# A change to a kernel

A Trainium2 kernel in Tile. Each change is traced through the code before it is run; then its result is given, and at the end why.

## The inputs

From the reference program:

~~~python
D_MODEL = 1024
BATCH = 1
SEQ = 512
DEPTH = 1
EPS = 1e-6
D_FF = 2816
FFN_RES_WEIGHT = 0.5
CONV_DIM = D_MODEL
CONV_K = 3
GLA_HEADS = 4
GLA_DK = D_MODEL // 2 // GLA_HEADS
GLA_DV = D_MODEL // GLA_HEADS
GLA_QK = GLA_HEADS * GLA_DK
GLA_V = GLA_HEADS * GLA_DV
GATE_RANK = 16
GATE_TAU = 16.0
CHUNK = 64
IN_SIZES = (CONV_DIM, CONV_DIM, CONV_DIM, GLA_QK, GLA_QK, GLA_V, GATE_RANK, GLA_V, D_MODEL, D_MODEL)
IN_COLS = sum(IN_SIZES)
SPLIT_POINTS = tuple(int(s) for s in np.cumsum(IN_SIZES)[:-1])
GRID_W = 64
NA_HEADS = 8
NA_HEAD_DIM = 64
NA_WIDTH = NA_HEADS * NA_HEAD_DIM
NA_ROWS = 8
NA_COLS = 16
RET_HEADS = 4
RET_QK_DIM = 64
RET_V_DIM = 2 * RET_QK_DIM
RET_QK_WIDTH = RET_HEADS * RET_QK_DIM
RET_V_WIDTH = RET_HEADS * RET_V_DIM
RET_CHUNK = 128
ROPE_BASE = 10000.0
MIX_WIDTH = NA_WIDTH + RET_V_WIDTH
IN_WIDTH = 3 * NA_WIDTH + 2 * RET_QK_WIDTH + 2 * RET_V_WIDTH
D_FF_2 = 4 * D_MODEL
NEG = -1e30
F32 = jnp.float32
_drawn_inputs = setup_inputs
def setup_inputs(seed=0):
    out = dict(first_inputs(seed))
    for name, value in second_inputs(seed + 1).items():
        if name != "x":
            out[name + "_2"] = value
    return out
def setup_inputs(seed=0):
    import zlib
    import numpy as np
    out = dict(_drawn_inputs(seed))
    spreads = {}
    factors = {'norm_ffn1_g': 3.689,
     'gate_b': 3.791,
     'gla_norm_g': 8.0,
     'norm_ffn2_g': 6.05,
     'na_rpb_2': 127.178,
     'ret_norm_gain_2': 18.836,
     'norm_mix_2': 3.119,
     'norm_mlp_2': 9.711,
     'norm_final_2': 19.085}
    for name, (base, spread) in spreads.items():
        noise = np.random.default_rng([zlib.crc32(name.encode()), seed]).standard_normal(out[name].shape)
        drawn = base * np.exp(spread * noise) if base else spread * noise
        out[name] = __import__('jax').numpy.asarray(drawn.astype(out[name].dtype))
    for name, factor in factors.items():
        out[name] = (out[name] * factor).astype(out[name].dtype)
    return out
~~~

## The kernel

This version passes the check below. Parts that the changes do not touch are left out, as marked.

~~~python
from collections import deque
from contextlib import ExitStack
import numpy as np
import concourse.bass as bass
import concourse.tile as tile
from concourse import mybir
from concourse._compat import with_exitstack
F32 = mybir.dt.float32
F32R = mybir.dt.float32r
I32 = mybir.dt.int32
AF = mybir.ActivationFunctionType
ALU = mybir.AluOpType
AX = mybir.AxisListType
P = 128
S = 512
D = 1024
KD = 8
DFF = 2816
KF = 22
DFF2 = 4096
# ... lines 21 to 26 stand in the diff
C_GB, C_RG, C_DEC, C_N = 88, 92, 96, 104
class Group:
    def __init__(self, w, kt, ops, evac, tok=False, pre=None):
        self.w, self.kt, self.ops, self.evac = w, kt, ops, evac
# ... lines 31 to 36 stand in the diff
        nc = self.nc = tc.nc
        self.const = ctx.enter_context(tc.tile_pool(name="const", bufs=1))
# ... lines 39 to 52 stand in the diff
        a = self.big.tile(list(shape), dt, tag=f"s{s}", name=f"s{s}")
        self.slot_of[id(a)] = (s, a)
        return a
    def drop(self, *tiles):
        for a in tiles:
            s, _ = self.slot_of.pop(id(a))
            self.free_slots.append(s)
    def sm(self, n, tag, dt=F32):
        return self.small.tile([P, n], dt, tag=tag, name=tag)
    def acc(self):
        return self.ps.tile([P, S], F32, tag="acc", name="acc")
    def ma(self):
# ... lines 65 to 80 stand in the diff
        raw = self.wp.tile([P, 1024], F32, tag="raw", name="raw")
        self.nc.sync.dma_start(
            out=raw[:, :nk * wide].rearrange("p (k n) -> p k n", k=nk), in_=g.w[:, k0:k0 + nk, :]
        )
        return raw
    def split_w(self, c, raw):
        g, k0, nk = c
        n = nk * (512 if g.tok else P * len(g.ops))
        hi = self.wp.tile([P, 1024], F32R, tag="hi", name="hi")
        lo = self.wp.tile([P, 1024], F32R, tag="lo", name="lo")
# ... lines 91 to 93 left out
    def run(self):
# ... lines 95 to 97 left out
        for i, (g, k0, nk) in enumerate(chunks):
# ... lines 99 to 109 left out
            for kk in range(nk):
                k = k0 + kk
                st, sp = k == 0, k == g.kt - 1
# ... lines 113 to 121 left out
                else:
                    for m, op in enumerate(g.ops):
                        xh, xl = op[k]
                        o = (kk * len(g.ops) + m) * P
                        wh, wl = hi[:, o:o + P], lo[:, o:o + P]
# ... lines 127 to 134 stand in the diff
            self.pump()
    def col(self, name, m):
        c = GAIN[name] + m
        return self.cst[:, c:c + 1]
    def split(self, src, scale=None):
        nc = self.nc
        hi, lo = self.t(F32R), self.t(F32R)
# ... lines 142 to 148 left out
    def square_sum(self, total, src, scale=1.0):
# ... lines 150 to 154 left out
        sq = self.t()
        nc.scalar.activation(sq, src, AF.Square, scale=scale)
# ... lines 157 to 165 left out
        for _ in range(3):
# ... lines 167 to 169 left out
    def col_sums(self, ps, c0, total):
        for b in range(4):
            a = total[:, b * P:b * P + P]
            self.nc.tensor.matmul(ps[:, c0 + b:c0 + b + 1], lhsT=a, rhs=self.ones[:, 0:1], start=True, stop=True)
    def row(self, y):
        nc = self.nc
        dg = self.t()
        nc.vector.tensor_tensor(
            dg.rearrange("p (b j) -> p b j", b=4),
            self.ident.unsqueeze(1).to_broadcast([P, 4, P]),
            y.unsqueeze(2).to_broadcast([P, 4, P]), ALU.mult,
        )
        return dg
    def spread(self, dg):
        nc = self.nc
        ps = self.ma()
        nc.tensor.matmul(ps, lhsT=self.ones, rhs=dg, start=True, stop=True)
        self.drop(dg)
        r = self.t()
# ... lines 189 to 195 stand in the diff
        m = self.sm(4, "nm")
        y = self.sm(4, "ny")
        self.nc.vector.tensor_scalar(m, ps[:, 0:4], 1.0 / D, EPS, ALU.mult, ALU.add)
        if mode == "twice":
# ... lines 200 to 204 left out
        if mode == "twice":
# ... lines 206 to 210 left out
            v.tensor_scalar(m3, m2[:, 4:8], 1.0, EPS, ALU.mult, ALU.add)
            self.rsqrt(z, m3)
            s = self.sm(4, "ns")
            v.tensor_tensor(s, z, y, ALU.mult)
# ... lines 215 to 227 stand in the diff
    def gate_up(j):
        def evac(ps):
            c.finish(box["gen"])
            r = box["R"]
# ... lines 232 to 244 left out
        def evac(ps):
            for i in range(2):
                m = 2 * g + i
                nc.vector.scalar_tensor_tensor(x[m], ps[i], 0.5, x[m], ALU.mult, ALU.add)
                if g == 3 and i == 0:
                    for j in range(KF):
                        c.drop(*h[j])
                after(m)
# ... lines 253 to 257 left out
class Next:
    def __init__(self, c, x, gain, mode="plain"):
        self.c, self.x, self.gain, self.mode = c, x, gain, mode
        self.xs, self.box, self.tot = {}, {}, [None, None]
    def __call__(self, m):
        c = self.c
        if self.gain is not None:
            g = c.gfm[:, m:m + 1] if self.mode == "twice" else c.col(self.gain, m)
            self.xs[m] = c.split(self.x[m], g)
        self.tot[0] = c.square_sum(self.tot[0], self.x[m])
# ... lines 268 to 276 stand in the diff
    q, k, v, on, cs, os_, m1, ms, cf = {}, {}, {}, {}, {}, {}, {}, {}, {}
    gl = {}
    B64 = lambda a: a.rearrange("p (n c) -> p n c", c=64)
    wide = lambda a: a.unsqueeze(2).to_broadcast([P, 8, 64])
    def qk(g):
        def evac(ps):
            c.finish(box["gen"])
            for i in range(2):
                dst, j, scale = (q, 2 * g + i, P ** -0.5) if g < 2 else (k, 2 * g - 4 + i, 1.0)
                dst[j] = c.t()
                nc.vector.scalar_tensor_tensor(dst[j], ps[i], scale, box["R"], ALU.mult, ALU.mult)
        return evac
    def glr(ps):
        gl["lr"] = c.t()
        nc.vector.tensor_tensor(gl["lr"], ps[0], box["R"], ALU.mult)
    def values(g):
        def evac(ps):
            for b in range(4):
# ... lines 295 to 302 stand in the diff
        one = c.ones[:, 0:1]
# ... lines 304 to 310 stand in the diff
            gb = c.cst[:, C_GB + h:C_GB + h + 1]
            a_.activation(e, ps, AF.Abs, bias=gb)
# ... lines 313 to 338 stand in the diff
            st[h, 0] = None
            o[h] = (c.t(), c.t())
        def part_a(h, pr):
            qr, kr, ks, qi, dec = prep[h]
# ... lines 343 to 348 left out
            kt = c.t(shape=(P, P))
            a_.activation(kt, ps[:, P:2 * P], AF.Copy)
            live[h, pr] = (sc, kt)
        def part_b(h, pr):
            sc, kt = live[h, pr]
            dec = prep[h][4]
# ... lines 355 to 371 left out
        def part_c(h, pr):
# ... lines 373 to 387 left out
            for d in range(2):
                a_.activation(o[h][d][:, pr * P:pr * P + P], ps[:, P * d:P * d + P], AF.Copy)
            for ch in (2 * pr, 2 * pr + 1):
                s = st.pop((h, ch))
                if s is not None:
# ... lines 393 to 446 stand in the diff
            a, y = c.t(), c.t()
            nc.vector.tensor_tensor(a, ps[0], r, ALU.mult)
            nc.vector.tensor_tensor(a, ps[1], a, ALU.mult)
# ... lines 450 to 457 left out
    def conv_out(g):
        def evac(ps):
            for i in range(2):
                m = 2 * g + i
                nc.vector.tensor_tensor(cf[m], ps[i], cf[m], ALU.mult)
                cs[m] = c.split(cf[m])
                c.drop(cf[m])
# ... lines 465 to 472 stand in the diff
            nc.vector.tensor_tensor(s, ps[1], s, ALU.mult)
            m1[j] = s
            if j == KD - 1:
                for m in range(KD):
                    c.drop(*cs[m])
# ... lines 478 to 483 stand in the diff
                nc.vector.tensor_tensor(s, ps[i], box["R"], ALU.mult)
                nc.scalar.activation(s, s, AF.Silu)
                nc.gpsimd.tensor_tensor(s, s, on[m], ALU.mult)
                c.drop(on[m])
                os_[m] = c.split(s)
                c.drop(s)
        return evac
    def merge_gla(j):
        def evac(ps):
            s = c.t()
            nc.vector.tensor_tensor(s, ps[0], box["R"], ALU.mult)
# ... lines 495 to 505 left out
        def evac(ps):
            for i in range(2):
                m = 2 * g + i
                nc.vector.tensor_tensor(x[m], ps[i], x[m], ALU.add)
                if m == KD - 1:
                    for j in range(KD):
                        c.drop(*ms[j])
                after(m)
# ... lines 514 to 519 left out
        c.plan.append(Group(w_v[g], KD, [xs], values(g), tok=True))
# ... lines 521 to 524 left out
    for j in range(KD):
        c.plan.append(Group(w[next(it)], KD, [xs, cs], merge_conv(j)))
    for g in range(4):
        c.plan.append(Group(w[next(it)], KD, [xs, xs], gate_o(g)))
    for j in range(KD):
# ... lines 530 to 684 stand in the diff
            sc = 1.0 if kind == "q" else 0.125
            v_.scalar_tensor_tensor(a, ps[0], sc, box["S"], ALU.mult, ALU.mult)
            v_.scalar_tensor_tensor(b, ps[1], sc, box["S"], ALU.mult, ALU.mult)
            p_.tensor_tensor(t, a, cos, ALU.mult)
            p_.tensor_tensor(u, b, sin, ALU.mult)
            v_.tensor_tensor(t, t, u, ALU.subtract)
            p_.tensor_tensor(a, a, sin, ALU.mult)
            p_.tensor_tensor(u, b, cos, ALU.mult)
            v_.tensor_tensor(a, a, u, ALU.add)
# ... lines 694 to 761 stand in the diff
            if j == 3:
                v_.tensor_tensor(sd, ps, lo, ALU.mult)
            elif j:
                v_.tensor_tensor(sd[:, 0:n], ps[:, 0:n], lo[:, 384 - n:384], ALU.mult)
# ... lines 766 to 768 left out
        def part_b(h, j):
            if j == 0:
                outs[h] = c.mc()
            sd = sds.pop((h, j))
            nc.tensor.matmul(outs[h], lhsT=rv[j][:, h * P:h * P + P], rhs=sd, start=j == 0, stop=j == 3)
# ... lines 774 to 820 stand in the diff
                m = 2 * g + i
                v_.tensor_tensor(x[m], ps[i], x[m], ALU.add)
                if m == KD - 1:
                    for j in range(KD):
# ... lines 825 to 839 stand in the diff
    nc = c.nc
    xs, box = src.xs, src.box
    HT = DFF2 // P // 2
    for half in range(2):
        h = {}
        def up(g, h=h, half=half):
            def evac(ps):
# ... lines 847 to 849 left out
                    nc.vector.tensor_tensor(z, ps[i], box["R"], ALU.mult)
# ... lines 851 to 859 left out
            def evac(ps):
                for i in range(2):
                    m = 2 * g + i
                    nc.vector.tensor_tensor(x[m], ps[i], x[m], ALU.add)
                    if g == 3 and i == 0:
                        for j in range(HT):
                            c.drop(*h[j])
                    if half == 1:
                        after(m)
# ... lines 869 to 877 left out
):
# ... lines 879 to 881 left out
    c.cst = c.const.tile([P, C_N], F32, name="cst")
    c.ident = c.const.tile([P, P], F32, name="ident")
    c.ones = c.const.tile([P, P], F32, name="ones")
    c.mask = c.const.tile([P, P], I32, name="mask")
# ... lines 886 to 891 stand in the diff
    x = {}
    for m in range(KD):
        x[m] = c.t()
        nc.sync.dma_start(out=x[m], in_=xt[m])
    nc.scalar.dma_start(out=c.ident, in_=ident)
    nc.scalar.dma_start(out=c.mask, in_=mask)
# ... lines 898 to 903 stand in the diff
        nc.gpsimd.memset(t, 0.0)
    nc.vector.tensor_tensor(c.gfm, c.cst[:, GAIN["gf"]:GAIN["gf"] + 8], c.cst[:, GAIN["gm2"]:GAIN["gm2"] + 8], ALU.mult)
# ... lines 906 to 925 left out
def _pack(w, cols, wide=256, rows=None):
    k = w.shape[0] // P
    g = len(cols) // wide
    return np.ascontiguousarray(w[:, cols].reshape(k, P, g, wide).transpose(2, 1, 0, 3))
def _tiles(*starts):
    return np.concatenate([np.arange(s, s + P) for s in starts])
def _layout(i):
# ... lines 933 to 936 left out
    dec = np.concatenate([f["ret_decay_fwd_2"][0], f["ret_decay_bwd_2"][0]])
# ... lines 938 to 948 left out
    nm = np.zeros((P, 7, 16), np.float32)
# ... lines 950 to 958 left out
    wide = np.zeros((8, 15, 63 + 16), np.float32)
# ... lines 960 to 968 left out
    a["cos"] = np.tile(np.cos(ang).T, (4, 1))
    a["sin"] = np.tile(np.sin(ang).T, (4, 1))
# ... lines 971 to 976 left out
    cb, cc, cu, q, k, v, lr, r, ga, gb = np.cumsum([0, D, D, D, 512, 512, D, 16, D, D]).tolist()
# ... lines 978 to 988 left out
    a["mix_w"] = np.concatenate(parts)
    a["mix_v"] = _pack(w, np.arange(v, v + D), 512)
    lrw = np.zeros((D, P), np.float32)
    lrw[:, :16] = w[:, lr:lr + 16]
# ... lines 993 to 1001 stand in the diff
    return {n: np.ascontiguousarray(v) for n, v in a.items()}
_INS = [
    "xt", "cst", "ident", "mask", "nmask", "gwu", "rpbw", "cos", "sin", "dist", "f1_gu", "f1_dn", "mix_w",
    "mix_v", "mix_glr", "f2_gu", "f2_dn", "at_w", "at_rv", "at_out", "up", "dn",
]
_OUT = ((KD, P, S), "float32")
def kernel(**inputs):
# ... lines 1009 to 1013 left out
    for name in _INS:
        arr = laid[name]
        arrays[f"in_{name}_dram"] = arr
        args.append(nc.dram_tensor(f"in_{name}_dram", arr.shape, mybir.dt.from_np(arr.dtype), kind="ExternalInput").ap())
    args.append(nc.dram_tensor("out_0_dram", _OUT[0], mybir.dt.from_np(np.dtype(_OUT[1])), kind="ExternalOutput").ap())
# ... lines 1019 to 1022 left out
~~~

## The check

Each version is built for the chip and then run in the instruction-level simulator with its race detector on. The run must end, and the outputs must be finite and agree with the reference within bounds. A version can fail by a data race, a semaphore race, a deadlock, NaN or inf, wrong values, a read of memory that it has not written, or a refusal by the build. The simulator fills memory that was never written with NaN and refuses most reads of bytes that still belong to an earlier tile. Tile gives a tile its slot at its first write; tiles of one tag take their slots in the order in which the code first writes them, while other ready work may be reordered; a deadlock over slots is found when the kernel is built. The race detector takes semaphore waits and drains, with what follows from them, as order. Queue order serves between TensorE's matmuls and transposes, except in the row-tile case below; on another engine it does not order a compute instruction's write after an earlier compute instruction's read, whatever the distance. It also counts as data races, when nothing orders them, two engines on one PSUM bank and 32-partition quadrant, reads included; two matmuls from different row tiles of one tiling mode into one bank and quadrant; and two Pool instructions in which different Q7 cores both read or both write the same 16 partitions, the cores being counted from each operand's start partition. A wait on an engine's compute instruction covers its earlier compute instructions. Most reads of SBUF or PSUM bytes last written under another tensor's name are refused, padding included.

## Change 1, to the kernel above

~~~diff
--- before.py
+++ after.py
@@ -21,6 +21,7 @@
 EPS = 1e-6
 MAGIC = float(0x5F3759DF)
 NSLOT = 78
+RET_STEP, NA_FIRST, NA_STEP, NA_HALF = 2, 8, 1.3, 25
 GAIN = {
     n: i * 8 for i, n in enumerate(["g1", "gm", "g3", "gf", "gm2", "gp", "gl", "gn", "cw0", "cw1", "cw2"])
 }
@@ -31,6 +32,14 @@
         self.tok, self.pre = tok, pre
         step = 2 if tok else 4
         self.chunks = [(k, min(step, kt - k)) for k in range(0, kt, step)]
+def timeline(events):
+    events = sorted(events, key=lambda e: e[0])
+    now = 0
+    for at, f in events:
+        while now < at:
+            now += 1
+            yield
+        f()
 class Core:
     def __init__(self, ctx, tc):
         self.tc = tc
@@ -39,14 +48,14 @@
         self.big = ctx.enter_context(tc.tile_pool(name="big", bufs=1))
         self.small = ctx.enter_context(tc.tile_pool(name="small", bufs=4))
         self.wp = ctx.enter_context(tc.tile_pool(name="wp", bufs=3))
-        self.ps = ctx.enter_context(tc.tile_pool(name="ps", bufs=5, space=bass.MemoryType.PSUM))
+        self.ps = ctx.enter_context(tc.tile_pool(name="ps", bufs=4, space=bass.MemoryType.PSUM))
         self.pm = ctx.enter_context(tc.tile_pool(name="pm", bufs=2, space=bass.MemoryType.PSUM))
-        self.po = ctx.enter_context(tc.tile_pool(name="po", bufs=1, space=bass.MemoryType.PSUM))
+        self.po = ctx.enter_context(tc.tile_pool(name="po", bufs=2, space=bass.MemoryType.PSUM))
         self.free_slots = deque(range(NSLOT))
         self.slot_of = {}
         self.low = NSLOT
         self.plan = []
-        self.side = deque()
+        self.side = []
     def t(self, dt=F32, shape=(P, S)):
         s = self.free_slots.popleft()
         self.low = min(self.low, len(self.free_slots))
@@ -65,16 +74,18 @@
         return self.pm.tile([P, S], F32, tag="ma", name="ma")
     def mc(self):
         return self.po.tile([P, S], F32, tag="mc", name="mc")
-    def pump(self, n=1):
-        while n and self.side:
+    def pump(self):
+        for gen in list(self.side):
             try:
-                next(self.side[0])
-                n -= 1
+                next(gen)
             except StopIteration:
-                self.side.popleft()
+                self.side.remove(gen)
+    def spawn(self, gen):
+        self.side.append(gen)
+        return gen
     def finish(self, gen):
         while gen in self.side:
-            self.pump(1)
+            self.pump()
     def load(self, c):
         g, k0, nk = c
         wide = 512 if g.tok else P * len(g.ops)
@@ -127,8 +138,7 @@
                         nc.tensor.matmul(g.acc[m], lhsT=wh, rhs=xh, start=st, stop=False)
                         nc.tensor.matmul(g.acc[m], lhsT=wh, rhs=xl, start=False, stop=False)
                         nc.tensor.matmul(g.acc[m], lhsT=wl, rhs=xh, start=False, stop=sp)
-                    if kk % 2 == 1 or k == g.kt - 1:
-                        self.pump()
+                    self.pump()
             if k0 + nk == g.kt:
                 g.evac(g.acc)
         while self.side:
@@ -189,7 +199,8 @@
         nc.scalar.activation(r, ps, AF.Copy)
         return r
     def norm(self, box, totals, mode="plain"):
-        yield
+        for _ in range(4):
+            yield
         ps = self.ma()
         for n, a in enumerate(totals):
             self.col_sums(ps, 4 * n, a)
@@ -215,13 +226,32 @@
             box["s"] = s
         dg = self.row(y)
         dg2 = self.row(s) if mode == "twice" else None
-        yield
+        for _ in range(3):
+            yield
         box["R"] = self.spread(dg)
         if dg2 is not None:
             box["S"] = self.spread(dg2)
-def next_input(c, src, m, gain, xs, tot):
-    xs[m] = c.split(src, c.col(gain, m))
-    tot[0] = c.square_sum(tot[0], src)
+def log_decay(c):
+    v_, a_ = c.nc.vector, c.nc.scalar
+    z = c.cst[:, C_DEC:C_DEC + 8]
+    y, w2, t, u = (c.sm(8, f"lg{i}") for i in range(4))
+    a_.activation(y, z, AF.Exp)
+    v_.tensor_scalar(t, y, -1.0, 2.0, ALU.mult, ALU.add)
+    v_.reciprocal(t, t)
+    v_.tensor_tensor(t, t, y, ALU.mult)
+    v_.tensor_tensor(w2, t, t, ALU.mult)
+    v_.tensor_scalar(u, w2, 1.0 / 19, 1.0 / 17, ALU.mult, ALU.add)
+    for n in (15, 13, 11, 9, 7, 5, 3, 1):
+        v_.tensor_tensor(u, u, w2, ALU.mult)
+        v_.tensor_scalar(u, u, 1.0 / n, None, ALU.add)
+    v_.tensor_tensor(u, u, t, ALU.mult)
+    v_.tensor_scalar(c.lg, u, -2.0, None, ALU.mult)
+    v_.tensor_scalar(t, y, -1.0, 1.0, ALU.mult, ALU.add)
+    a_.activation(w2, t, AF.Ln)
+    near = c.sm(8, "lgi", I32)
+    v_.tensor_scalar(near, y, 0.5, None, ALU.is_gt)
+    v_.copy_predicated(c.lg, near, w2)
+    v_.tensor_scalar(c.nlg, c.lg, -1.0, None, ALU.mult)
 def plan_swiglu(c, w_gu, w_down, x, xs, box, gain, after):
     nc = c.nc
     h = {}
@@ -268,9 +298,7 @@
         if self.mode == "twice":
             self.tot[1] = c.square_sum(self.tot[1], self.x[m], c.col("gf", m))
         if m == KD - 1:
-            gen = c.norm(self.box, [a for a in self.tot if a is not None], self.mode)
-            self.box["gen"] = gen
-            c.side.append(gen)
+            self.box["gen"] = c.spawn(c.norm(self.box, [a for a in self.tot if a is not None], self.mode))
 def plan_mixer(c, w, w_v, w_glr, x, src, gwu, after):
     nc = c.nc
     xs, box = src.xs, src.box
@@ -295,8 +323,7 @@
                 v[b, g] = c.t()
                 nc.scalar.activation(v[b, g], ps[b], AF.Copy, scale=box["y"][:, b:b + 1])
             if g == 1:
-                gl["gen"] = gla()
-                c.side.append(gl["gen"])
+                gl["gen"] = c.spawn(gla())
         return evac
     def gla():
         v_, a_, p_ = nc.vector, nc.scalar, nc.gpsimd
@@ -304,7 +331,7 @@
         units = [(h, pr) for h in range(4) for pr in range(4)]
         st, live, prep, o = {}, {}, {}, {}
         ysum = c.sm(16, "gm")
-        def prepare(h):
+        def prep1(h):
             ps = c.ma()
             nc.tensor.matmul(ps, lhsT=gwu[:, h * P:h * P + P], rhs=gl["lr"][0:16, :], start=True, stop=True)
             z, e = c.t(), c.t()
@@ -313,26 +340,28 @@
             v_.tensor_scalar(z, ps, gb, 0.0, ALU.add, ALU.min)
             a_.activation(e, e, AF.Exp, scale=-1.0)
             a_.activation(e, e, AF.Ln, bias=one)
-            yield
-            v_.tensor_tensor(z, z, e, ALU.subtract)
-            b = e
+            prep[h] = (z, e)
+        def prep2(h):
+            z, b = prep[h]
+            v_.tensor_tensor(z, z, b, ALU.subtract)
             v_.tensor_tensor_scan(b, c.reset, z, 0.0, ALU.mult, ALU.add)
             b3 = B64(b)
             ref, last = b3[:, :, 31], b3[:, :, 63]
             er, dec = c.sm(8, "er"), c.sm(8, "dec")
+            v_.tensor_tensor(B64(z), b3, wide(ref), ALU.subtract)
+            ep, em = c.t(), c.t()
             a_.activation(er, ref, AF.Exp, scale=1.0 / 16)
             a_.activation(dec, last, AF.Exp, scale=1.0 / 16)
-            ep, em = c.t(), c.t()
-            v_.tensor_tensor(B64(z), b3, wide(ref), ALU.subtract)
             a_.activation(ep, z, AF.Exp, scale=1.0 / 16)
             a_.activation(em, z, AF.Exp, scale=-1.0 / 16)
-            yield
             v_.tensor_tensor(B64(z), wide(last), b3, ALU.subtract)
             a_.activation(z, z, AF.Exp, scale=1.0 / 16)
+            prep[h] = (ep, em, z, b, er, dec)
+        def prep3(h):
+            ep, em, z, qi, er, dec = prep[h]
             p_.tensor_tensor(ep, ep, q[h], ALU.mult)
             v_.tensor_tensor(em, em, k[h], ALU.mult)
             v_.tensor_tensor(z, z, k[h], ALU.mult)
-            qi = b
             v_.tensor_tensor(B64(qi), B64(ep), wide(er), ALU.mult)
             c.drop(q[h], k[h])
             prep[h] = (ep, em, z, qi, dec)
@@ -393,54 +422,51 @@
                     c.drop(s)
             if pr == 3:
                 c.drop(*prep[h][:4])
-                tot = c.square_sum(None, o[h][0])
-                tot = c.square_sum(tot, o[h][1])
-                yield
-                yield
-                pt = c.ma()
-                c.col_sums(pt, 0, tot)
-                c.drop(tot)
-                v_.tensor_scalar(ysum[:, 4 * h:4 * h + 4], pt[:, 0:4], 1.0 / 256, EPS, ALU.mult, ALU.add)
-        nc.scalar.preload_act_table_set("natural_log_exp_and_others")
-        pend = deque()
-        for h in range(5):
-            if h < 4:
-                for _ in prepare(h):
-                    yield
-                    if pend:
-                        for f in pend.popleft():
-                            yield from f()
-                yield
-            if h < 4:
-                for pr in range(4):
-                    part_a(h, pr)
-                    yield
-                    part_b(h, pr)
-                    yield
-                    pend.append([lambda h=h, pr=pr: part_c(h, pr)])
-                    if len(pend) > 1 or pr == 3:
-                        for f in pend.popleft():
-                            yield from f()
-        while pend:
-            for f in pend.popleft():
-                yield
-                yield from f()
-        for b in range(4):
-            for g in range(2):
-                c.drop(v[b, g])
-        c.drop(gl["lr"])
-        yield
-        y = c.sm(16, "gy")
-        c.rsqrt(y, ysum)
-        for h in range(4):
-            dg = c.row(y[:, 4 * h:4 * h + 4])
-            yield
-            r = c.spread(dg)
+        def head_sum(h):
+            tot = c.square_sum(None, o[h][0])
+            live[h] = c.square_sum(tot, o[h][1])
+        def head_mean(h):
+            pt = c.ma()
+            tot = live.pop(h)
+            c.col_sums(pt, 0, tot)
+            c.drop(tot)
+            v_.tensor_scalar(ysum[:, 4 * h:4 * h + 4], pt[:, 0:4], 1.0 / 256, EPS, ALU.mult, ALU.add)
+        def head_roots():
+            live["y"] = c.sm(16, "gy")
+            c.rsqrt(live["y"], ysum)
+            for b in range(4):
+                for g in range(2):
+                    c.drop(v[b, g])
+            c.drop(gl["lr"])
+        def head_row(h):
+            live[h] = c.row(live["y"][:, 4 * h:4 * h + 4])
+        def head_scale(h):
+            r = c.spread(live.pop(h))
             for d in range(2):
                 t = o[h][d]
                 v_.scalar_tensor_tensor(t, t, c.col("gl", 2 * h + d), r, ALU.mult, ALU.mult)
                 on[2 * h + d] = t
             c.drop(r)
+        nc.scalar.preload_act_table_set("natural_log_exp_and_others")
+        ev = []
+        step = 4
+        for h in range(4):
+            t0 = 14 + 4 * step * h
+            ev += [(t0 - 13, lambda h=h: prep1(h)), (t0 - 9, lambda h=h: prep2(h)), (t0 - 5, lambda h=h: prep3(h))]
+            for pr in range(4):
+                t = t0 + step * pr
+                ev += [
+                    (t, lambda h=h, pr=pr: part_a(h, pr)),
+                    (t + 3, lambda h=h, pr=pr: part_b(h, pr)),
+                    (t + 6, lambda h=h, pr=pr: part_c(h, pr)),
+                ]
+            t = t0 + 4 * step + 4
+            ev += [(t, lambda h=h: head_sum(h)), (t + 5, lambda h=h: head_mean(h))]
+        t += 7
+        ev += [(t, head_roots), (t + 1, c.log_decay)]
+        for h in range(4):
+            ev += [(t + 2 + 2 * h, lambda h=h: head_row(h)), (t + 5 + 2 * h, lambda h=h: head_scale(h))]
+        return timeline(ev)
     def conv(m):
         def evac(ps):
             r = box["R"]
@@ -465,8 +491,6 @@
         return evac
     def merge_conv(j):
         def evac(ps):
-            if j == 0:
-                c.finish(gl["gen"])
             s = c.t()
             nc.vector.tensor_tensor(s, ps[0], box["R"], ALU.mult)
             nc.scalar.activation(s, s, AF.Sigmoid)
@@ -478,6 +502,7 @@
         return evac
     def gate_o(g):
         def evac(ps):
+            c.finish(gl["gen"])
             for i in range(2):
                 m = 2 * g + i
                 s = c.t()
@@ -530,155 +555,54 @@
         c.plan.append(Group(w[next(it)], KD, [xs, os_], merge_gla(j)))
     for g in range(4):
         c.plan.append(Group(w[next(it)], KD, [ms, ms], proj(g)))
+MIX_ORDER = (4, 5, 0, 1, 6, 7, 2, 3)
 def plan_attention(c, w, w_rv, w_out, x, src, rpbw, dram, after):
     nc = c.nc
     xs, box = src.xs, src.box
     v_, a_, p_ = nc.vector, nc.scalar, nc.gpsimd
-    nq, nk, nv, nvt, rr, rv, rg, ms = {}, {}, {}, {}, {}, {}, {}, {}
-    st = {}
+    nq, nk, nv, nvt, rr, rv, ms = {}, {}, {}, {}, {}, {}, {}
+    st, dw, o = {}, {}, {}
+    at = {m: i for i, m in enumerate(MIX_ORDER)}
     perm_n = lambda a: a.rearrange("p (r b c) -> p r b c", b=4, c=16)
     perm_p = lambda a: a.rearrange("p (b r c) -> p r b c", b=4, c=16)
     BLOCKS = [(0, 2), (0, 3), (1, 3), (2, 2)]
     def new_x(m):
         v_.scalar_tensor_tensor(x[m], x[m], c.col("gf", m), box["R"], ALU.mult, ALU.mult)
-    def qk(g):
+        if m == KD - 1:
+            c.drop(box["R"])
+    def distances():
+        d = {}
+        lg = c.lg
+        def load():
+            d[0], d[1] = c.t(), c.t()
+            nc.sync.dma_start(out=d[0], in_=dram["dist"][:, 0:512])
+            nc.sync.dma_start(out=d[1], in_=dram["dist"][:, 384:896])
+            st["cos"], st["sin"] = c.t(), c.t()
+            nc.sync.dma_start(out=st["cos"], in_=dram["cos"])
+            nc.sync.dma_start(out=st["sin"], in_=dram["sin"])
+            nc.scalar.preload_act_table_set("natural_log_exp_and_others")
+        def terms(h, i):
+            u, e = c.t(), c.t()
+            a_.activation(u, d[i], AF.Relu, scale=c.nlg[:, h:h + 1])
+            a_.activation(e, d[i], AF.Relu, scale=lg[:, 4 + h:5 + h])
+            p_.tensor_tensor(e, e, u, ALU.add)
+            c.drop(u)
+            dw[h, i] = e
+        def expo(h, i):
+            a_.activation(dw[h, i], dw[h, i], AF.Exp, scale=-1.0)
+            if (h, i) == (3, 1):
+                c.drop(d[0], d[1])
+        ev = [(0, load)]
+        for n in range(8):
+            h, i = divmod(n, 2)
+            ev += [(4 + 3 * n, lambda h=h, i=i: terms(h, i)), (8 + 3 * n, lambda h=h, i=i: expo(h, i))]
+        return timeline(ev)
+    def rotary(kind):
         def evac(ps):
             c.finish(box["gen"])
-            for i in range(2):
-                dst, j = (nq, 2 * g + i) if g < 2 else (nk, 2 * g - 4 + i)
-                dst[j] = c.t()
-                v_.tensor_tensor(perm_p(dst[j]), perm_n(ps[i]), perm_n(box["S"]), ALU.mult)
-                new_x(2 * g + i)
-            if g == 3:
-                c.drop(box["R"])
-        return evac
-    def na_values(g):
-        def evac(ps):
-            for i in range(2):
-                nvt[2 * g + i] = c.t()
-                v_.tensor_tensor(perm_p(nvt[2 * g + i]), perm_n(ps[i]), perm_n(box["S"]), ALU.mult)
-            if g == 1:
-                st["na"] = attend()
-                c.side.append(st["na"])
-        return evac
-    def attend():
-        units = [(h, b) for h in range(8) for b in range(4)]
-        nc.scalar.preload_act_table_set("natural_log_exp_and_others")
-        live, bias = {}, {}
-        out = {}
-        def load_bias(h):
-            t = c.t()
-            b4 = t[:, 0:384].rearrange("p (d q) -> p d q", d=3)
-            for r in range(8):
-                nc.sync.dma_start(
-                    out=b4[16 * r:16 * r + 16], in_=rpbw[:, h, :, (7 - r) * 16:(15 - r) * 16]
-                )
-            bias[h] = t
-        def mask_bias(h):
-            t = bias[h]
-            mid, ends = c.t(), c.t()
-            spans = [(ends[:, 0:256], 0, 128, 2), (mid[:, 0:384], 2, 0, 3), (ends[:, 256:512], 5, 0, 2)]
-            for o, mb, bo, n in spans:
-                p_.tensor_tensor(
-                    o.rearrange("p (k r c) -> p k r c", k=n, c=16),
-                    t[:, bo:bo + n * P].rearrange("p (k r c) -> p k r c", k=n, c=16),
-                    c.nmask[:, mb * 16:(mb + n) * 16].rearrange("p (k c) -> p k c", c=16).unsqueeze(2).to_broadcast([P, n, 8, 16]),
-                    ALU.add,
-                )
-            c.drop(t)
-            bias[h] = (mid, ends)
-        def part_a(h, b):
-            k0, n = BLOCKS[b]
-            w_ = n * P
-            if b == 0:
-                mask_bias(h)
-                if h + 2 < 8:
-                    load_bias(h + 2)
-            mid, ends = bias[h]
-            bm = mid[:, 0:w_] if b in (1, 2) else ends[:, 0:256] if b == 0 else ends[:, 256:512]
-            r = slice(64 * (h % 2), 64 * (h % 2) + 64)
-            ps = c.ma()
-            nc.tensor.matmul(ps[:, 0:w_], lhsT=nq[h // 2][r, b * P:b * P + P], rhs=nk[h // 2][r, k0 * P:k0 * P + w_], start=True, stop=True)
-            e = c.t()
-            mx, sm, rc = c.sm(1, "mx"), c.sm(1, "sm"), c.sm(1, "rc")
-            v_.scalar_tensor_tensor(e[:, 0:w_], ps[:, 0:w_], 0.125, bm, ALU.mult, ALU.add)
-            v_.tensor_reduce(mx, e[:, 0:w_], AX.X, ALU.max, negate=True)
-            a_.activation(e[:, 0:w_], e[:, 0:w_], AF.Exp, bias=mx, accum_out=sm)
-            v_.reciprocal(rc, sm)
-            p_.tensor_scalar(e[:, 0:w_], e[:, 0:w_], rc, 1.0, ALU.mult, ALU.mult)
-            live[h, b] = e
-            if b == 3:
-                c.drop(mid, ends)
-        def part_b(h, b):
-            k0, n = BLOCKS[b]
-            e = live[h, b]
-            ps = c.ma()
-            for i in range(n):
-                nc.tensor.transpose(ps[:, i * P:i * P + P], e[:, i * P:i * P + P], c.ident)
-            a_.activation(e[:, 0:n * P], ps[:, 0:n * P], AF.Copy)
-        def part_c(h, b):
-            k0, n = BLOCKS[b]
-            e = live.pop((h, b))
-            j, r = h // 2, slice(64 * (h % 2), 64 * (h % 2) + 64)
-            if h % 2 == 0 and b == 0:
-                out[j] = c.mc()
-            for i in range(n):
-                nc.tensor.matmul(
-                    out[j][r, b * P:b * P + P], lhsT=nv[k0 + i][:, h * 64:h * 64 + 64], rhs=e[:, i * P:i * P + P],
-                    start=i == 0, stop=i == n - 1,
-                )
-            c.drop(e)
-            if h % 2 == 1 and b == 3:
-                hi, lo = c.t(F32R), c.t(F32R)
-                ps = out.pop(j).rearrange("p (b r c) -> p r b c", b=4, c=16)
-                a_.activation(perm_n(hi), ps, AF.Copy)
-                v_.tensor_tensor(perm_n(lo), ps, perm_n(hi.bitcast(F32)), ALU.subtract)
-                ms[j] = (hi, lo)
-        load_bias(0)
-        load_bias(1)
-        for b in range(4):
-            yield
-            ps = c.ma()
-            for j in range(4):
-                nc.tensor.transpose(ps[:, j * P:j * P + P], nvt[j][:, b * P:b * P + P], c.ident)
-            nv[b] = c.t()
-            a_.activation(nv[b], ps, AF.Copy)
-        for j in range(4):
-            c.drop(nvt[j])
-        yield
-        for i in range(len(units) + 2):
-            if i < len(units):
-                part_a(*units[i])
-            if 0 <= i - 1 < len(units):
-                part_b(*units[i - 1])
-            if i >= 2:
-                part_c(*units[i - 2])
-            yield
-        for b in range(4):
-            c.drop(nq[b], nk[b], nv[b])
-    def decay():
-        lg = c.sm(8, "lg")
-        z = c.cst[:, C_DEC:C_DEC + 8]
-        y, w2, t, u = (c.sm(8, f"lg{i}") for i in range(4))
-        a_.activation(y, z, AF.Exp)
-        v_.tensor_scalar(t, y, -1.0, 2.0, ALU.mult, ALU.add)
-        v_.reciprocal(t, t)
-        v_.tensor_tensor(t, t, y, ALU.mult)
-        v_.tensor_tensor(w2, t, t, ALU.mult)
-        v_.tensor_scalar(u, w2, 1.0 / 19, 1.0 / 17, ALU.mult, ALU.add)
-        for n in (15, 13, 11, 9, 7, 5, 3, 1):
-            v_.tensor_tensor(u, u, w2, ALU.mult)
-            v_.tensor_scalar(u, u, 1.0 / n, None, ALU.add)
-        v_.tensor_tensor(u, u, t, ALU.mult)
-        v_.tensor_scalar(lg, u, -2.0, None, ALU.mult)
-        v_.tensor_scalar(t, y, -1.0, 1.0, ALU.mult, ALU.add)
-        a_.activation(w2, t, AF.Ln)
-        big = c.sm(8, "lgi", I32)
-        v_.tensor_scalar(big, y, 0.5, None, ALU.is_gt)
-        v_.copy_predicated(lg, big, w2)
-        return lg
-    def rotary(kind):
-        def evac(ps):
+            if kind == "q":
+                st["dist"] = c.spawn(distances())
+                c.pump()
             a, b = c.t(), c.t()
             t, u = c.t(), c.t()
             cos, sin = st["cos"], st["sin"]
@@ -694,68 +618,29 @@
             c.drop(b, u)
             dst = [c.t(), c.t()]
             for h in range(4):
-                d, o = dst[h // 2], 64 * (h % 2)
-                nc.sync.dma_start(out=d[o:o + 32, :], in_=t[32 * h:32 * h + 32, :])
-                nc.sync.dma_start(out=d[o + 32:o + 64, :], in_=a[32 * h:32 * h + 32, :])
+                d, r = dst[h // 2], 64 * (h % 2)
+                nc.sync.dma_start(out=d[r:r + 32, :], in_=t[32 * h:32 * h + 32, :])
+                nc.sync.dma_start(out=d[r + 32:r + 64, :], in_=a[32 * h:32 * h + 32, :])
             c.drop(t, a)
             rr[kind] = dst
             if kind == "k":
                 c.drop(cos, sin)
         return evac
-    def load_rotary():
-        st["cos"], st["sin"] = c.t(), c.t()
-        nc.sync.dma_start(out=st["cos"], in_=dram["cos"])
-        nc.sync.dma_start(out=st["sin"], in_=dram["sin"])
     def ret_values(ps):
         for b in range(4):
             rv[b] = c.t()
             a_.activation(rv[b], ps[b], AF.Copy, scale=box["s"][:, b:b + 1])
-    def ret_gate(g):
-        def evac(ps):
-            if g == 1:
-                c.finish(st["na"])
-            for i in range(2):
-                s = c.t()
-                v_.tensor_tensor(s, ps[i], box["S"], ALU.mult)
-                rg[2 * g + i] = s
-            if g == 1:
-                for i in range(4):
-                    a_.activation(rg[i], rg[i], AF.Silu)
-                c.drop(box["S"])
-                for m in range(KD):
-                    c.drop(*xs[m])
-                st["ret"] = retain()
-                c.finish(st["na"])
-                for _ in st["ret"]:
-                    pass
-        return evac
+        c.finish(st["dist"])
+        st["ret"] = c.spawn(retain())
     def retain():
-        nc.scalar.preload_act_table_set("natural_log_exp_and_others")
-        lg = decay()
-        d0, d1 = c.t(), c.t()
-        nc.sync.dma_start(out=d0, in_=dram["dist"][:, 0:512])
-        nc.sync.dma_start(out=d1, in_=dram["dist"][:, 384:896])
-        nlg = c.sm(8, "nlg")
-        v_.tensor_scalar(nlg, lg, -1.0, None, ALU.mult)
-        dw, o, cen, sds, outs = {}, {}, {}, {}, {}
-        def weigh(h):
-            dw[h] = []
-            for d in (d0, d1):
-                u, e = c.t(), c.t()
-                v_.tensor_scalar(u, d, 0.0, lg[:, h:h + 1], ALU.max, ALU.mult)
-                v_.tensor_scalar(e, d, 0.0, nlg[:, 4 + h:5 + h], ALU.min, ALU.mult)
-                v_.tensor_tensor(e, e, u, ALU.add)
-                a_.activation(e, e, AF.Exp)
-                c.drop(u)
-                dw[h].append(e)
+        sds, outs, sq = {}, {}, {}
+        sums = c.sm(16, "gm")
         def part_a(h, j):
-            if j == 0 and h + 1 < 4:
-                weigh(h + 1)
             r = slice(64 * (h % 2), 64 * (h % 2) + 64)
             ps = c.ma()
             nc.tensor.matmul(ps, lhsT=rr["k"][h // 2][r, j * P:j * P + P], rhs=rr["q"][h // 2][r, :], start=True, stop=True)
             sd = c.t()
-            lo, hi = dw[h]
+            lo, hi = dw[h, 0], dw[h, 1]
             n = j * P
             if j < 3:
                 v_.tensor_tensor(sd[:, n:], ps[:, n:], hi[:, 0:512 - n], ALU.mult)
@@ -774,47 +659,173 @@
             c.drop(sd)
             if j == 3:
                 o[h] = c.t()
-                a_.activation(o[h], outs[h], AF.Copy)
+                a_.activation(o[h], outs.pop(h), AF.Copy)
         def centre(h):
             ps = c.ma()
-            nc.tensor.matmul(ps, lhsT=c.ones, rhs=o[h], start=True, stop=True)
-            v_.scalar_tensor_tensor(o[h], ps, -1.0 / P, o[h], ALU.mult, ALU.add)
-            cen[h] = c.square_sum(None, o[h])
+            nc.tensor.matmul(ps, lhsT=c.centre, rhs=o[h], start=True, stop=True)
+            a_.activation(o[h], ps, AF.Copy)
+            sq[h] = c.square_sum(None, o[h])
+        def spreads(h):
+            ps = c.ma()
+            c.col_sums(ps, 0, sq[h])
+            c.drop(sq[h])
+            v_.tensor_scalar(sums[:, 4 * h:4 * h + 4], ps[:, 0:4], 1.0 / P, EPS, ALU.mult, ALU.add)
+        def roots():
+            st["y"] = c.sm(16, "gy")
+            c.rsqrt(st["y"], sums)
+            for b in range(4):
+                c.drop(rv[b])
+            c.drop(*rr["q"], *rr["k"])
+        def rows(h):
+            sq[h] = c.row(st["y"][:, 4 * h:4 * h + 4])
         def scale(h):
+            r = c.spread(sq[h])
+            v_.scalar_tensor_tensor(o[h], o[h], c.cst[:, C_RG + h:C_RG + h + 1], r, ALU.mult, ALU.mult)
+            c.drop(r)
+        ev = []
+        for h in range(4):
+            for j in range(4):
+                t = RET_STEP * (4 * h + j)
+                ev += [(t, lambda h=h, j=j: part_a(h, j)), (t + 3, lambda h=h, j=j: part_b(h, j))]
+            ev += [(t + 6, lambda h=h: centre(h)), (t + 11, lambda h=h: spreads(h))]
+        t += 12
+        ev.append((t, roots))
+        for h in range(4):
+            ev += [(t + 2 + 2 * h, lambda h=h: rows(h)), (t + 5 + 2 * h, lambda h=h: scale(h))]
+        return timeline(ev)
+    def ret_gate(g):
+        def evac(ps):
+            if g == 1:
+                c.finish(st["ret"])
+            rg = [c.t(), c.t()]
+            for i in range(2):
+                v_.tensor_tensor(rg[i], ps[i], box["S"], ALU.mult)
+                a_.activation(rg[i], rg[i], AF.Silu)
+            if g == 1:
+                c.drop(box["S"])
+                for m in range(KD):
+                    c.drop(*xs[m])
+            else:
+                st["rg"] = rg
+                return
+            for h, r in enumerate(st["rg"] + rg):
+                p_.tensor_tensor(r, r, o[h], ALU.mult)
+                ms[at[4 + h]] = c.split(r)
+                c.drop(r, o[h])
+            c.finish(st["na"])
+        return evac
+    def heads(kind):
+        def evac(ps):
+            for i, (dst, j) in enumerate(kind):
+                dst[j] = c.t()
+                v_.tensor_tensor(perm_p(dst[j]), perm_n(ps[i]), perm_n(box["S"]), ALU.mult)
+            if (len(nq), len(nvt)) == (1, 2):
+                st["na"] = c.spawn(attend())
+            if new_left:
+                for _ in range(2):
+                    new_x(new_left.pop(0))
+        return evac
+    new_left = list(range(KD))
+    def attend():
+        units = [(h, b) for h in range(8) for b in range(4)]
+        nc.scalar.preload_act_table_set("natural_log_exp_and_others")
+        live, bias = {}, {}
+        out = {}
+        def load_bias(h):
+            t = c.t()
+            b4 = t[:, 0:384].rearrange("p (d q) -> p d q", d=3)
+            for r in range(8):
+                nc.sync.dma_start(
+                    out=b4[16 * r:16 * r + 16], in_=rpbw[:, h, :, (7 - r) * 16:(15 - r) * 16]
+                )
+            bias[h] = t
+        def mask_bias(h):
+            t = bias[h]
+            mid, ends = c.t(), c.t()
+            spans = [(ends[:, 0:256], 0, 128, 2), (mid[:, 0:384], 2, 0, 3), (ends[:, 256:512], 5, 0, 2)]
+            for d, mb, bo, n in spans:
+                p_.tensor_tensor(
+                    d.rearrange("p (k r c) -> p k r c", k=n, c=16),
+                    t[:, bo:bo + n * P].rearrange("p (k r c) -> p k r c", k=n, c=16),
+                    c.nmask[:, mb * 16:(mb + n) * 16].rearrange("p (k c) -> p k c", c=16).unsqueeze(2).to_broadcast([P, n, 8, 16]),
+                    ALU.add,
+                )
+            c.drop(t)
+            bias[h] = (mid, ends)
+        def values(half, b):
             ps = c.ma()
-            c.col_sums(ps, 0, cen[h])
-            c.drop(cen[h])
-            m, y = c.sm(4, "nm"), c.sm(4, "ny")
-            v_.tensor_scalar(m, ps[:, 0:4], 1.0 / P, EPS, ALU.mult, ALU.add)
-            c.rsqrt(y, m)
-            cen[h] = c.row(y)
-            v_.scalar_tensor_tensor(o[h], o[h], c.cst[:, C_RG + h:C_RG + h + 1], rg[h], ALU.mult, ALU.mult)
-        def close(h):
-            r = c.spread(cen[h])
-            v_.tensor_tensor(o[h], o[h], r, ALU.mult)
-            ms[4 + h] = c.split(o[h])
-            c.drop(o[h], r, rg[h])
-        weigh(0)
-        yield
-        units = [(h, j) for h in range(4) for j in range(4)]
-        todo = {}
-        for i in range(len(units) + 12):
-            if i < len(units):
-                part_a(*units[i])
-            if i == len(units):
-                c.drop(d0, d1)
-            if 2 <= i < len(units) + 2:
-                h, j = units[i - 2]
-                part_b(h, j)
-                if j == 3:
-                    todo[i + 1], todo[i + 3], todo[i + 6] = (centre, h), (scale, h), (close, h)
-            if i in todo:
-                f, h = todo.pop(i)
-                f(h)
-            yield
+            for j in range(2):
+                nc.tensor.transpose(ps[:, j * P:j * P + P], nvt[2 * half + j][:, b * P:b * P + P], c.ident)
+            if half == 0:
+                nv[b] = c.t()
+            a_.activation(nv[b][:, 256 * half:256 * half + 256], ps[:, 0:256], AF.Copy)
+            if b == 3:
+                c.drop(nvt[2 * half], nvt[2 * half + 1])
+        def part_a(h, b):
+            k0, n = BLOCKS[b]
+            w_ = n * P
+            mid, ends = bias[h]
+            bm = mid[:, 0:w_] if b in (1, 2) else ends[:, 0:256] if b == 0 else ends[:, 256:512]
+            r = slice(64 * (h % 2), 64 * (h % 2) + 64)
+            ps = c.ma()
+            nc.tensor.matmul(ps[:, 0:w_], lhsT=nq[h // 2][r, b * P:b * P + P], rhs=nk[h // 2][r, k0 * P:k0 * P + w_], start=True, stop=True)
+            e = c.t()
+            mx, sm, rc = c.sm(1, "mx"), c.sm(1, "sm"), c.sm(1, "rc")
+            v_.scalar_tensor_tensor(e[:, 0:w_], ps[:, 0:w_], 0.125, bm, ALU.mult, ALU.add)
+            v_.tensor_reduce(mx, e[:, 0:w_], AX.X, ALU.max, negate=True)
+            a_.activation(e[:, 0:w_], e[:, 0:w_], AF.Exp, bias=mx, accum_out=sm)
+            live[h, b] = (e, sm, rc)
+            if b == 3:
+                c.drop(mid, ends)
+                if h % 2:
+                    c.drop(nq[h // 2], nk[h // 2])
+        def norm(h, b):
+            e, sm, rc = live[h, b]
+            w_ = BLOCKS[b][1] * P
+            v_.reciprocal(rc, sm)
+            p_.tensor_scalar(e[:, 0:w_], e[:, 0:w_], rc, 1.0, ALU.mult, ALU.mult)
+        def part_b(h, b):
+            k0, n = BLOCKS[b]
+            e = live[h, b][0]
+            ps = c.ma()
+            for i in range(n):
+                nc.tensor.transpose(ps[:, i * P:i * P + P], e[:, i * P:i * P + P], c.ident)
+            a_.activation(e[:, 0:n * P], ps[:, 0:n * P], AF.Copy)
+        def part_c(h, b):
+            k0, n = BLOCKS[b]
+            e = live.pop((h, b))[0]
+            j, r = h // 2, slice(64 * (h % 2), 64 * (h % 2) + 64)
+            if h % 2 == 0 and b == 0:
+                out[j] = c.mc()
+            for i in range(n):
+                nc.tensor.matmul(
+                    out[j][r, b * P:b * P + P], lhsT=nv[k0 + i][:, h * 64:h * 64 + 64], rhs=e[:, i * P:i * P + P],
+                    start=i == 0, stop=i == n - 1,
+                )
+            c.drop(e)
+            if h % 2 == 1 and b == 3:
+                hi, lo = c.t(F32R), c.t(F32R)
+                ps = out.pop(j).rearrange("p (b r c) -> p r b c", b=4, c=16)
+                a_.activation(perm_n(hi), ps, AF.Copy)
+                v_.tensor_tensor(perm_n(lo), ps, perm_n(hi.bitcast(F32)), ALU.subtract)
+                ms[at[j]] = (hi, lo)
+            if (h, b) == (7, 3):
+                for k in range(4):
+                    c.drop(nv[k])
+        ev = [(0, lambda: load_bias(0)), (1, lambda: load_bias(1))]
         for b in range(4):
-            c.drop(rv[b])
-        c.drop(*rr["q"], *rr["k"])
+            ev += [(b, lambda b=b: values(0, b)), (NA_HALF + b, lambda b=b: values(1, b))]
+        for i, (h, b) in enumerate(units):
+            t = NA_FIRST + int(NA_STEP * i)
+            if b == 0:
+                ev.append((t - 4, lambda h=h: mask_bias(h)))
+                if h + 2 < 8:
+                    ev.append((t, lambda h=h: load_bias(h + 2)))
+            ev += [
+                (t, lambda h=h, b=b: part_a(h, b)), (t + 2, lambda h=h, b=b: norm(h, b)),
+                (t + 4, lambda h=h, b=b: part_b(h, b)), (t + 6, lambda h=h, b=b: part_c(h, b)),
+            ]
+        return timeline(ev)
     def proj(g):
         def evac(ps):
             for i in range(2):
@@ -825,15 +836,15 @@
                         c.drop(*ms[j])
                 after(m)
         return evac
-    for g in range(4):
-        c.plan.append(Group(w[g], KD, [xs, xs], qk(g)))
+    x2 = [xs, xs]
+    c.plan.append(Group(w[0], KD, x2, rotary("q")))
+    c.plan.append(Group(w[1], KD, x2, rotary("k")))
+    c.plan.append(Group(w_rv, KD, [xs], ret_values, tok=True))
+    kinds = [[(nq, 0), (nk, 0)], [(nvt, 0), (nvt, 1)], [(nq, 1), (nk, 1)], [(nq, 2), (nk, 2)], [(nvt, 2), (nvt, 3)], [(nq, 3), (nk, 3)]]
+    for i, kind in enumerate(kinds):
+        c.plan.append(Group(w[2 + i], KD, x2, heads(kind)))
     for g in range(2):
-        c.plan.append(Group(w[4 + g], KD, [xs, xs], na_values(g), pre=load_rotary if g else None))
-    c.plan.append(Group(w[6], KD, [xs, xs], rotary("q")))
-    c.plan.append(Group(w[7], KD, [xs, xs], rotary("k")))
-    c.plan.append(Group(w_rv, KD, [xs], ret_values, tok=True))
-    for g in range(2):
-        c.plan.append(Group(w[8 + g], KD, [xs, xs], ret_gate(g)))
+        c.plan.append(Group(w[8 + g], KD, x2, ret_gate(g)))
     for g in range(4):
         c.plan.append(Group(w_out[g], KD, [ms, ms], proj(g)))
 def plan_mlp(c, w_up, w_down, x, src, after):
@@ -886,6 +897,10 @@
     c.nmask = c.const.tile([P, 112], F32, name="nmask")
     c.sct = [c.const.tile([P, P], F32, name=f"sct{i}") for i in range(2)]
     c.gfm = c.const.tile([P, 8], F32, name="gfm")
+    c.lg = c.const.tile([P, 8], F32, name="lg")
+    c.nlg = c.const.tile([P, 8], F32, name="nlg")
+    c.centre = c.const.tile([P, P], F32, name="centre")
+    c.log_decay = lambda: log_decay(c)
     c.reset = c.const.tile([P, S], F32, name="reset")
     gw = c.const.tile([16, S], F32, name="gw")
     nc.sync.dma_start(out=c.cst, in_=cst)
@@ -898,6 +913,7 @@
     nc.scalar.dma_start(out=c.nmask, in_=nmask)
     nc.scalar.dma_start(out=gw, in_=gwu)
     nc.vector.memset(c.ones, 1.0)
+    nc.gpsimd.tensor_scalar(c.centre, c.ident, 1.0, -1.0 / P, ALU.mult, ALU.add)
     nc.gpsimd.memset(c.reset, 1.0)
     nc.gpsimd.memset(c.reset.rearrange("p (n c) -> p n c", c=64)[:, :, 0:1], 0.0)
     for t in c.sct:
@@ -993,9 +1009,10 @@
     a["mix_glr"] = _pack(lrw, np.arange(P), P)[0]
     w = f["w_in_2"][0]
     rot = np.concatenate([np.arange(h * 64 + o, h * 64 + o + 32) for o in (0, 32) for h in range(4)])
-    a["at_w"] = _pack(w, np.concatenate([np.arange(1536), 1536 + rot, 1792 + rot, np.arange(2560, 3072)]))
+    heads = _tiles(0, 512, 1024, 1152, 128, 640, 256, 768, 1280, 1408, 384, 896)
+    a["at_w"] = _pack(w, np.concatenate([1536 + rot, 1792 + rot, heads, np.arange(2560, 3072)]))
     a["at_rv"] = _pack(w, np.arange(2048, 2560), 512)[0]
-    a["at_out"] = _pack(f["w_out_2"][0], np.arange(D))
+    a["at_out"] = _pack(f["w_out_2"][0], np.arange(D))[:, :, list(MIX_ORDER)]
     a["up"] = _pack(f["w_up_2"][0], np.arange(DFF2))
     wd = f["w_down_2"][0]
     a["dn"] = np.concatenate([_pack(wd[:DFF2 // 2], np.arange(D)), _pack(wd[DFF2 // 2:], np.arange(D))])
~~~

### Trace

1. The hunks, in order.
- Constants `RET_STEP, NA_FIRST, NA_STEP, NA_HALF`; a `timeline` generator.
- PSUM pools: `ps` 5→4, `po` 1→2; `side` becomes a list.
- `pump` advances every generator; `run` pumps once per `kk`.
- `norm` yields 4 and 3 times; `log_decay` becomes a function over const tiles.
- `Next` and `values` use `spawn`; `gla` returns a timeline; its `finish` moves from `merge_conv` to `gate_o`.
- `plan_attention` reordered: rotary and retention first, neighbourhood attention beside retention.
- Setup adds `lg`, `nlg`, `centre`; the layout permutes `at_w` and `at_out`.

2. PSUM: 4 + 2 + 2 = 8 one-bank tiles, against 8 banks. A tok group uses 4 `acc` tiles, a paired group 2. Each group's evacuation stands before the next group's first matmul, so four slots cannot form a cycle. The total closes at exactly eight.

3. SBUF: slots 78·2048 = 159744, `wp` 3·3·4096 = 36864. The const growth is 512 + 32 + 32 bytes, and the four-deep small tags `lg` and `nlg` go away, returning 256. Net growth is about 320 bytes before padding, small.

4. Could `timeline` skip or misorder events? Sorting is stable; `while now < at` yields `at` times before `f()`. Event 0 runs on the first `next`. In `rotary("q")`, `c.spawn(distances())` and then `c.pump()` therefore run `load`, which fills `st["cos"]` before the next lines read it. No event calls `pump`, so no generator is re-entered.

5. GLA times: head 0 has `t0 = 14`: prep1 at 1, prep2 at 5, prep3 at 9; a/b/c at 14/17/20, then 18/21/24, 22/25/28, 26/29/32. Now part_c(pr) precedes part_b(pr+1), where formerly it followed. Does part_c drop a state that part_b needs? It pops `st` at `2 * pr` and `2 * pr + 1`; the next pair starts at `2*pr + 2`. The lines that build states are left out; what is printed removes no later index.

6. Head 1 has `t0 = 30`: prep1 at 17, prep3 at 25, while head 0's `prep[0]` is dropped at 32 under its own key. Head 3: `t0 = 62`, sum at 82, mean at 87, roots at 89, `log_decay` at 90, rows at 91..97, scales at 94..100. `v` and `lr` are dropped at 89, after part_c of head 3 at 80. `live[h]` cannot meet `live[h, pr]`, as the keys differ. `part_c` loses its printed yields and is called plainly; lines inside it are left out.

7. Who completes GLA before `on` is read? `gate_o` calls `c.finish(gl["gen"])` first. `merge_conv` reads `cs`, not `on`. `c.lg` and `c.nlg` are also written by then, well before `terms` reads them. Closed.

8. Decay algebra: old exponent is max(d,0)·lg[h] + min(d,0)·(−lg[4+h]). New: Relu(d·nlg[h]) + Relu(d·lg[4+h]), then Exp with scale −1. With lg negative the two agree. `terms` for n = 7 is at 25, `expo` at 29 drops `d`. `ret_values` finishes `dist` before spawning `retain`, so all eight `dw` exist. The Trainium skill allows a per-partition scale operand on ScalarE.

9. Retention: part_a at 2(4h+j), part_b three later. Head 0's last part_b is 9, head 1's first 11. For h = 3: part_a 30, part_b 33, centre 36, spreads 41, roots 42, scales 47..53. `rr` and `rv` are dropped at 42, after their last reads. `c.centre` is I − 1/128, symmetric, so its matmul subtracts the mean; `ident` is loaded before `c.centre` is computed. Three lines at the end of part_a are left out, so whether they release `dw` cannot be told.

10. Does attention run ahead of its inputs? It is spawned at `kinds[1]`, where `len(nq)` is 1 and `len(nvt)` is 2. Eight pumps per group give times 0..7 in `kinds[2]`, 8..15 in `kinds[3]`, 16..23 in `kinds[4]`, 24..31 in `kinds[5]`. `values(1, 0)` at 25 needs `nvt[2]`, `nvt[3]`, made after 23: met. Head 2 starts at 18, with `nq[1]` made after 7; head 4 at 28, `nq[2]` after 15; head 6 at 39, `nq[3]` after 31. No `finish` intervenes among these groups to speed the clock.

11. `nv` is half written until 25..28. Heads 0..3 read columns 0..255 only; head 4's part_c is at 34. `mask_bias(2)` at 14 follows `load_bias(2)` at 8. `sm` lives from t to t+2, at most about three units, within four slots. `nq` is dropped at the odd head's last part_a, its last reader.

12. Could `mc` deadlock with attention and retention sharing two slots? `out[0]` is taken at attend time 14, about retain time 30; only `outs[3]` (27 to 33) overlaps. Each stream holds one tile, so two slots suffice in code order.

13. PSUM conflicts: score matmuls on partitions 0–63 and 64–127 are different row tiles. Each gets its own `ma` bank, evacuated before reuse, so the wait on the evacuation orders the two. Accumulating `outs[h]` and `out[j]` lie in separate banks, so one group's start flag cannot clear the other's bits; the Trainium skill limits the clearing to the bank written.

14. Layout: `heads` tiles 0,512 / 1024,1152 / 128,640 / 256,768 / 1280,1408 / 384,896 match `kinds`. `_pack` gives (g, P, k, wide), so `[:, :, list(MIX_ORDER)]` permutes k; `at[m]` stores `ms` at the same position. `ret_gate(1)` finishes `ret`, then `na`, before `proj` reads `ms`.

15. Slots: the attention base is x 8 + xs 16 + R, S = 26. Around retain time 30: rr 4, rv 4, o 4, sd and sums 4, nq/nk 4–6, nvt and nv 6, biases 6, e 6: about 66. Even a few live `dw` leave this under 78. In GLA mid-run the estimate is about 65.

16. Forecast: no fault follows from the printed lines. The riskiest new access is `values(1, b)` reading `nvt[2]` and `nvt[3]` at 25; it closes on `kinds[4]` being evacuated after time 23. Remaining doubt lies in the slot peak and the left-out lines of part_a. A pass is expected.

Verdict before the run: it passes the check (chance of passing: 80 in 100).

### Result

The version passed the check.

## Why change 1 passed

A near version deadlocked:

~~~text
DeadlockException: Deadlock detected!
Tile mc_9603 (needed by I-9604, InstMatmult from kernel.py::801) is waiting for a slot of tag 'mc' (without tag= or offset=, a tile's tag is its name) of pool 'po' (bufs=1); all of that tag's slots are held by mc_9520.
Tile raw_9871 (needed by I-9872, InstDMACopy from kernel.py::93) is waiting for a slot of tag 'raw' (without tag= or offset=, a tile's tag is its name) of pool 'wp' (bufs=3); all of that tag's slots are held by raw_9533, raw_9656, raw_9765.
If the tiles on a line above must be live at the same time, raise bufs= for their tag or give some of them another tag.
  line 1036, in kernel: with tile.TileContext(nc) as tc:
~~~

From that version to this one:

~~~diff
--- before.py
+++ after.py
@@ -49,7 +49,7 @@
         self.small = ctx.enter_context(tc.tile_pool(name="small", bufs=4))
         self.wp = ctx.enter_context(tc.tile_pool(name="wp", bufs=3))
-        self.ps = ctx.enter_context(tc.tile_pool(name="ps", bufs=5, space=bass.MemoryType.PSUM))
+        self.ps = ctx.enter_context(tc.tile_pool(name="ps", bufs=4, space=bass.MemoryType.PSUM))
         self.pm = ctx.enter_context(tc.tile_pool(name="pm", bufs=2, space=bass.MemoryType.PSUM))
-        self.po = ctx.enter_context(tc.tile_pool(name="po", bufs=1, space=bass.MemoryType.PSUM))
+        self.po = ctx.enter_context(tc.tile_pool(name="po", bufs=2, space=bass.MemoryType.PSUM))
         self.free_slots = deque(range(NSLOT))
         self.slot_of = {}
~~~

The easiest place to break was the `mc` tag. `retain` and `attend` now advance together in `pump`, and each keeps one accumulator open across several events.

With eight pumps per group, attention trails retention by 16 ticks. `outs[3]` is first written at retention time 27 and gets its other matmuls at 29, 31 and 33. `out[0]` is first written at attention time 14, which is retention time 30, so that write falls in the middle of the `outs[3]` group.

With `bufs=1`, the `out[0]` matmul needs the slot that `outs[3]` holds. That slot is freed only after matmuls issued later on the same engine, a cycle. The near version's message says this: `mc_9603`, needed by InstMatmult I-9604, waits in pool `po` while `mc_9520` holds its only slot. That the two are `out[0]` and `outs[3]` is likely; the message gives no code names. The `raw` wait is likely a consequence of the stalled matmuls.

`bufs=2` on `po` gives each stream its own slot. The Trainium skill gives 8 PSUM banks, and 4 + 2 + 2 fills them, so `ps` gave up one; a tok group still needs only four `acc` tiles. The slot rule comes from the message, the overlap from the code.

On a chip. No chip run of this version is shown, and a pass in the simulator leaves that open.

The trace in hindsight. The forecast was right. Step 12 decided it: `out[0]` at retention time 30 lies inside `outs[3]`, 27 to 33, and two slots suffice. The near version's deadlock bears that out. Step 2 closed the other half, the eight banks.

Step 15 is false in "Around retain time 30" with "o 4" and "nvt and nv 6". `o[3]` is made at 33, so `o` holds 3. `nvt[0]` and `nvt[1]` are dropped at attention time 3, and `nvt[2]`, `nvt[3]` come only after `kinds[4]`, so those names hold 4. "sd and sums 4" and "e 6" are each one too many: two `sd` tiles and `sq[2]` are live then, and five `e` tiles, those of the `part_a` events at 9, 10, 11, 13 and 14. The total there was a guess, and when `dw` is released is in left-out lines. The pass settles the slot peak and the left-out GLA lines that steps 5 and 6 rested on, for this build only.

To carry over. When two generators that were run one after the other are interleaved, tabulate on one clock when each opens and closes its PSUM accumulator, and check that the tag has a slot for every accumulator open at once and that all the pools still fit in eight banks.
